# A change to a kernel

A Trainium2 kernel in raw Bass. Each change is traced through the code before it is run; then its result is given, and at the end why.

## The inputs

From the reference program:

~~~python
D_MODEL = 1024
BATCH = 1
SEQ = 256
DEPTH = 2
HEAD_DIM = 64
HEADS_PER_GROUP = 8
DILATION_GROUPS = ((128, 1), (512, 4), (2048, 16))
N_GROUPS = len(DILATION_GROUPS)
N_ATTN_HEADS = N_GROUPS * HEADS_PER_GROUP
QKV_WIDTH = N_ATTN_HEADS * HEAD_DIM
ATTN_OUT = HEADS_PER_GROUP * HEAD_DIM
CONV_WIDTH = D_MODEL
CONV_K = 3
D_FF = ((8 * D_MODEL // 3) + 127) // 128 * 128
IN_WIDTH = 3 * QKV_WIDTH + 3 * CONV_WIDTH + 2 * D_MODEL
NUM_BUCKETS = 32
MAX_DISTANCE = 2048
BLOCK = 128
N_SUB = 3
EPS = 1e-6
NEG_INF = -1e30
DEPTH_2 = 1
CHUNK = 64
N_HEADS = 16
N_KV_HEADS = 4
WINDOW = 128
WINDOW_CHUNKS = WINDOW // CHUNK
N_BUCKETS = 32
MAX_DISTANCE_2 = 128
LRU_WIDTH = D_MODEL
LRU_BLOCKS = 16
LRU_BLOCK = LRU_WIDTH // LRU_BLOCKS
CONV_WIDTH_2 = 4
LRU_C = 8.0
D_FF_2 = 2816
RMS_EPS = 1e-6
Q_W = N_HEADS * HEAD_DIM
KV_W = N_KV_HEADS * HEAD_DIM
IN_W = Q_W + 2 * KV_W + 2 * LRU_WIDTH
N_BRANCHES = 2
NEG_INF_2 = -1e30
_drawn_inputs = setup_inputs
def setup_inputs(seed=0):
    out = dict(first_inputs(seed))
    for name, value in second_inputs(seed + 1).items():
        if name != "x":
            out[name + "_2"] = value
    return out
def setup_inputs(seed=0):
    import zlib
    import numpy as np
    out = dict(_drawn_inputs(seed))
    spreads = {}
    factors = {'rg_a_b_2': 4.374, 'attn_sinks_2': 8.0, 'ffn2_post_g_2': 3.552}
    for name, (base, spread) in spreads.items():
        noise = np.random.default_rng([zlib.crc32(name.encode()), seed]).standard_normal(out[name].shape)
        drawn = base * np.exp(spread * noise) if base else spread * noise
        out[name] = __import__('jax').numpy.asarray(drawn.astype(out[name].dtype))
    for name, factor in factors.items():
        out[name] = (out[name] * factor).astype(out[name].dtype)
    return out
~~~

## The kernel

This version passes the check below. Parts that the changes do not touch are left out, as marked.

~~~python
import math
from contextlib import ExitStack
import concourse.bass as bass
from concourse import mybir
F32 = mybir.dt.float32
F32R = mybir.dt.float32r
ALU = mybir.AluOpType
ACT = mybir.ActivationFunctionType
AX = mybir.AxisListType.X
P = 128
T = 256
D = 1024
KC = D // P
FF = 2816
UC = 256
NG = FF // UC
DEPTH = 2
HD = 64
QKV = 1536
EPS = 1e-6
NEG = -1e30
ADA_UNITS = 3 * D // UC
STAGES = ("ffn", "mix1", "ffn", "ffn", "mix1", "ffn", "ffn", "mix2", "ffn")
UNITS = {"ffn": 3 * NG, "mix1": 48, "mix2": 34}
# ... lines 25 to 30 stand in the diff
V_C = 120
V_CONV = 200
# ... lines 33 to 36 left out
V_BA = 344
V_BX = 352
V_LAM = 360
V_BG = 368
# ... lines 41 to 46 left out
def slot_tables():
    slot, prev, full, last = [], [], [], {}
    raws = [32, 32, 32]
    for s, kind in enumerate(STAGES):
        for k in range(UNITS[kind]):
# ... lines 52 to 58 left out
            last[c] = n
            raws[n % 3] += 32 if is_up(s, k) else 16
# ... lines 61 to 66 stand in the diff
    phases = {0: (0, 8, 1, 8), 2: (3, 0, 3, 9), 3: (3, 9, 4, 8)}
    if s not in phases:
        return [None] * NG, [None] * NG
    p0, u0, p1, u1 = phases[s]
    units = [(p0, u) for u in range(u0, 12 if p1 > p0 else u1)] + [(p1, u) for u in range(u1 if p1 > p0 else 0)]
    twice = (4, 6, 8)[:len(units) - 9]
    units = iter(units)
# ... lines 74 to 95 left out
def build(nc, a, out):
    ctx = ExitStack()
    with ctx:
        def sb(name, shape, dt=F32, where=None):
            return (where or ctx).enter_context(nc.sbuf_tensor(name, shape, dt))
        def sem(name):
            return ctx.enter_context(nc.semaphore(name))
        scr1 = nc.dram_tensor("bias_lines_1", (24, 384), F32, kind="Internal").ap()
        scr2 = nc.dram_tensor("bias_lines_2", (16, 384), F32, kind="Internal").ap()
# ... lines 105 to 108 left out
        nh = sb("nh", [P, KC, T], F32R)
        nl = sb("nl", [P, KC, T], F32R)
        acc = sb("acc", [P, 3 * D])
        cH = sb("cH", [P, KC, T], F32R)
        cL = sb("cL", [P, KC, T], F32R)
        gate_b = sb("gate_b", [P, D])
        f1 = sb("f1", [P, 512])
        f2 = sb("f2", [P, 512])
        f3 = sb("f3", [P, 512])
        cpad = sb("cpad", [P, 2, T + 4])
        oH1 = sb("oH1", [P, 4, T], F32R)
        oL1 = sb("oL1", [P, 4, T], F32R)
        ident = sb("ident", [P, P])
        ones = sb("ones", [P, 1])
        vec = sb("vec", [P, 384])
        cs = sb("cs", [P, KC])
        cwl = sb("cwl", [P, 24])
        z8 = sb("z8", [P, KC])
        eps = sb("eps", [P, 2])
        spare = sb("spare", [P, 1])
        rstd = sb("rstd", [P, len(STAT)])
# ... lines 130 to 138 stand in the diff
        with ExitStack() as r:
            S = sb("S", [P, 2, 768], F32, r)
            pT = sb("pT", [P, 768], F32, r)
            B = sb("B", [P, 2, 768], F32, r)
# ... lines 143 to 166 left out
        with ExitStack() as r:
            oH2 = sb("oH2", [P, KC, T], F32R, r)
            oL2 = sb("oL2", [P, KC, T], F32R, r)
            with ExitStack() as rr:
                q2 = sb("q2", [P, KC, T], F32, rr)
                k2 = sb("k2", [P, 2, T], F32, rr)
                k2s = sb("k2s", [P, 2, T], F32, rr)
                v2 = sb("v2", [P, 2, T], F32, rr)
            with ExitStack() as rr:
                mH2 = sb("mH2", [P, KC, T], F32R, rr)
                mL2 = sb("mL2", [P, KC, T], F32R, rr)
                ya2 = sb("ya2", [P, 512], F32, rr)
                m322 = sb("m322", [P, 512], F32, rr)
        with ExitStack() as r:
            xn_a = sb("xn_a", [P, D], F32, r)
            ub_a = sb("ub_a", [P, KC, P], F32, r)
            sb("pad_a", [P, 2 * D], F32, r)
            final_b = sb("final_b", [P, D], F32, r)
            sb("pad_b", [P, D], F32, r)
# ... lines 186 to 191 stand in the diff
        def gains(A):
            if A < 6:
                return nsc[:, :], modt[:, 0:8]
            g = V_G2 + 16 * (A - 6)
            return vec[:, g:g + 8], None
# ... lines 197 to 201 left out
        PA = ctx.enter_context(nc.psum_tensor("PA", [P, 1024], F32))
        PB = ctx.enter_context(nc.psum_tensor("PB", [P, 1024], F32))
        PC = ctx.enter_context(nc.psum_tensor("PC", [P, 2048], F32))
        prod = [PA[:, 0:512], PA[:, 512:1024], PC[:, 1536:2048]]
        MOD = PB[:, 512:528]
        SC = PC[:, 0:1024]
        PT = PB[:, 0:768]
        OB = PC[:, 1024:1280]
        OT = PC[:, 1280:1536]
        RA = PB[:, 512:1024]
        RX = PC[:, 1536:2048]
# ... lines 213 to 220 left out
        hi_done, lo_done, unit_done = sem("hi_done"), sem("lo_done"), sem("unit_done")
        gu0_done, d_done = sem("gu0_done"), sem("d_done")
        sil_done, h32_done, hT_done = sem("sil_done"), sem("h32_done"), sem("hT_done")
        hH_done, hL_done = sem("hH_done"), sem("hL_done")
        x_in, x_done, sq_done, std_done = sem("x_in"), sem("x_done"), sem("sq_done"), sem("std_done")
        xn_done, tn_done, ua_done, ud_done = sem("xn_done"), sem("tn_done"), sem("ua_done"), sem("ud_done")
        nh_done, nl_done = sem("nh_done"), sem("nl_done")
        mod_done, mods_rdy = sem("mod_done"), sem("mods_rdy")
        gb_full, gate_mm, gate_rdy, fin_full = sem("gb_full"), sem("gate_mm"), sem("gate_rdy"), sem("fin_full")
        v_done = sem("v_done")
        b_full = [sem(f"b_full{i}") for i in range(2)]
        sc_done, lg_done, ex_done, t_done = sem("sc_done"), sem("lg_done"), sem("ex_done"), sem("t_done")
        pt_done, av_done, o_done = sem("pt_done"), sem("av_done"), sem("o_done")
        ot_done, oh_done, ol_done = sem("ot_done"), sem("oh_done"), sem("ol_done")
        cv_act, c32_done, cH_done = sem("cv_act"), sem("c32_done"), sem("cH_done")
        sg_done, m32_done = sem("sg_done"), sem("m32_done")
        mH_done, mL_done = sem("mH_done"), sem("mL_done")
        in_full, rel_full, ones_rdy = sem("in_full"), sem("rel_full"), sem("ones_rdy")
        const_done, rowsT, vec_done, cs_done = sem("const_done"), sem("rowsT"), sem("vec_done"), sem("cs_done")
        lines_mm, lines_sb, lines_out = sem("lines_mm"), sem("lines_sb"), sem("lines_out")
# ... lines 241 to 246 stand in the diff
        wg_v = a["ffn_w_gate"].rearrange("l j (k p) f -> (l j) p k f", p=P)
        wu_v = a["ffn_w_up"].rearrange("l j (k p) f -> (l j) p k f", p=P)
# ... lines 249 to 264 left out
        TAIL2 = [(k, j) for j in range(4) for k in ("ga", "gc", "ya", "yc")]
# ... lines 266 to 274 left out
        BANK1, BANK2 = tail_banks(TAIL1, True), tail_banks(TAIL2, False)
        def parts(block, s):
            if block == 1:
                h = s // 2
                return [(q1, g * 4 + h // 2, (h % 2) * HD, k1, g * 4 + h // 2, g * 512 + h * HD)
                        for g in range(3)]
            hp = s // 2
            kv = hp // 2
            return [(q2, hp, e * HD, k2 if kv % 2 == e else k2s, kv // 2, kv * HD)
                    for e in range(2)]
        def width(s):
            return P if s % 2 == 0 else 2 * P
# ... lines 287 to 293 left out
        def _(sp):
# ... lines 295 to 336 left out
            def tail(s, at, units, srcs, wo, ada):
                for n, (kind, j) in enumerate(units):
                    view, c0, w = srcs[kind]
                    load(BASE[s] + at + n, view[:, :, c0 + j * w:c0 + (j + 1) * w])
                    if ada and 2 <= n <= 12 and n % 2 == 0:
                        load_ada((ada, 5 + n // 2))
                for j in range(4):
                    load(BASE[s] + at + len(units) + j, wo[:, 2 * j:2 * j + 2, :])
# ... lines 345 to 364 left out
            for u in range(8):
# ... lines 366 to 371 left out
                sp.dma_start(raw[:, c, :].rearrange("p (k f) -> p k f", k=KC),
                             ada_v[0][:, :, u * UC:(u + 1) * UC]).then_inc(raw_full[c], 16)
            for l in range(DEPTH):
                ffn(3 * l, wg_v[2 * l], wu_v[2 * l], wd_v[2 * l])
# ... lines 376 to 382 stand in the diff
                  "yc": (wlru_v[0], 0, UC)}, wo2_v[0], None)
# ... lines 384 to 391 left out
        def _(gp):
            gp.memset(ident[:, :], 0.0).then_inc(const_done, 1)
            gp.memset(ones[:, :], 1.0).then_inc(const_done, 1)
            gp.memset(ones_w[:, :], 1.0).then_inc(ones_rdy, 1)
            gp.memset(eps[:, 0:1], EPS).then_inc(const_done, 1)
            gp.memset(eps[:, 1:2], 4 * EPS).then_inc(const_done, 1)
            gp.memset(z8[:, :], 0.0).then_inc(const_done, 1)
            gp.memset(cpad[:, :, 0:4], 0.0).then_inc(const_done, 1)
            gp.wait_ge(const_done, 6)
            gp.memset(relt1[32:33, :], 1.0).then_inc(const_done, 1)
            gp.wait_ge(const_done, 7)
            gp.affine_select(out=ident[:, :], in_=ident[:, :], compare_op=ALU.not_equal, fill=1.0,
                             base=0, pattern=[[-1, P]], channel_multiplier=1).then_inc(const_done, 1)
            def load_gate(s):
                if s:
                    gp.wait_ge(x_done, x_ready(s - 1, 1, 1))
                if s < 6:
                    l, sub = divmod(s, 3)
                    src = a["ada_b"][l:l + 1, sub * 3 * D + 2 * D:sub * 3 * D + 3 * D]
                else:
                    src = a[("ffn1_post_g_2", "mix_post_g_2", "ffn2_post_g_2")[s - 6]]
                gp.dma_start(gate_b[:, :], src.to_broadcast([P, D])).then_inc(gb_full, 16)
            load_gate(0)
# ... lines 415 to 431 stand in the diff
                    load_bias(h, 1, (nl_done, (3 * l + 1) * 8 + 8) if h < 2 else (lg_done, l * STEPS + (2 * h - 2)))
                gp.wait_ge(ol_done, 4 * l + 4)
                gp.memset(ones_w[:, :], 1.0).then_inc(ones_rdy, 1)
                load_gate(3 * l + 2)
                if l == DEPTH - 1:
                    gp.dma_start(final_b[:, :], a["final_g"].rearrange("(o d) -> o d", o=1).to_broadcast([P, D]))\
                        .then_inc(fin_full, 16)
                load_gate(3 * l + 3)
            gp.wait_ge(nl_done, 6 * 8 + 8)
            gp.memset(raw[:, 3, :], 0.0).then_inc(wrg_zero, 1)
            gp.wait_ge(wrg_zero, 1)
            for g, name in enumerate(("rg_a_w_2", "rg_x_w_2")):
                v = a[name].rearrange("l (c e) i j -> (l e) i c j", e=2)
                for e in range(2):
                    gp.dma_start(wrg[e * HD:(e + 1) * HD, g, :, e * HD:(e + 1) * HD], v[e]).then_inc(wrg_full, 16)
# ... lines 447 to 451 left out
        def _(act):
            A = nc.scalar.activation
            def split(n):
                act.wait_ge(raw_full[n % 3], RAW_FULL[n])
                if PREV[n] >= 0:
                    act.wait_ge(unit_done, PREV[n] + 1)
                A(parts_of(n)[0], raw[:, n % 3, :], ACT.Copy).then_inc(hi_done, 1)
            def after(n):
                act.wait_ge(unit_done, n + 1)
# ... lines 461 to 554 left out
            def tick(blk, st0, s0, k, n=4):
                if 1 <= k <= n:
                    s = s0 + k - 1
                    np_, w = len(parts(blk, s)), width(s)
                    act.wait_ge(t_done, st0 + s + 1)
                    if s >= 1:
                        act.wait_ge(av_done, st0 + s)
                    A(pT[:, 0:np_ * w], PT[:, 0:np_ * w], ACT.Copy).then_inc(pt_done, 1)
                if k < n:
                    s = s0 + k
                    np_, w = len(parts(blk, s)), width(s)
                    act.wait_ge(lg_done, st0 + s + 1)
                    if blk == 1:
# ... lines 568 to 576 stand in the diff
                act.wait_ge(ot_done, n + 1)
                A(oH[:, c, :], OT, ACT.Copy).then_inc(oh_done, 1)
            def tail(s, at, units, banks, to_gate, gbias, mH, m32, n0, per_chunk):
                b = BASE[s] + at
                for n, (kind, j) in enumerate(units):
                    if n == 0:
                        per_chunk()
                    after(b + n)
                    if kind in ("ga", "gc"):
                        dst = to_gate(kind, j)
                        if gbias is None:
                            A(dst[:, :], banks[n], ACT.Sigmoid).then_inc(sg_done, 1)
                        else:
                            for m in range(2):
                                c = gbias + (KC if kind == "ga" else 0) + 2 * j + m
                                i = A(dst[:, m * T:(m + 1) * T], banks[n][:, m * T:(m + 1) * T],
                                      ACT.Sigmoid, bias=vec[:, c:c + 1])
                            i.then_inc(sg_done, 1)
                    elif kind == "yc":
                        act.wait_ge(m32_done, n0 + j + 1)
                        A(mH[:, 2 * j:2 * j + 2, :].rearrange("p c t -> p (c t)"), m32[:, :], ACT.Copy)\
                            .then_inc(mH_done, 1)
                    split(b + n + 3)
                A(spare[:, :], eps[:, 0:1], ACT.Sqrt)
                split(b + len(units) + 3)
# ... lines 602 to 705 left out
                change(s + 2, nothing, mixer_behind(s + 3))
# ... lines 707 to 720 stand in the diff
                    A(lt, lw, ACT.Tanh, scale=-1.0)
                    A(ra, lw, ACT.Exp).then_inc(lru_a, 1)
                elif stage == 1:
                    act.wait_ge(lru_v, 6 * j + 3)
                    A(lt, lw, ACT.Sqrt).then_inc(lru_a, 1)
# ... lines 726 to 767 stand in the diff
            change(8, nothing, nothing)
        @block.vector
        def _(dve):
            V = nc.vector
            def split(n):
                dve.wait_ge(hi_done, n + 1)
                h, l = parts_of(n)
                V.tensor_tensor(l, raw[:, n % 3, :], h.bitcast(F32), ALU.subtract).then_inc(lo_done, 1)
            def after(n):
                dve.wait_ge(unit_done, n + 1)
            def ada_unit(col, slot, full, done):
# ... lines 779 to 782 left out
                for k in range(1, KC):
                    dve.drain()
# ... lines 785 to 930 left out
            def tick(blk, st0, s0, k, buse, n=4):
                if k < n:
                    s = s0 + k
# ... lines 934 to 964 stand in the diff
                    if s >= 1:
                        dve.wait_ge(o_done, st0 + s)
                    if blk == 1:
                        V.reciprocal(rinv[:, 0:1], ssum[:, s % 4, 0:1])
                        dve.drain()
                        h, t = s // 2, s % 2
                        V.tensor_scalar(otok[:, (h // 2) % 2, t, (h % 2) * HD:(h % 2 + 1) * HD],
# ... lines 972 to 979 stand in the diff
                        for e in range(2):
                            i = V.tensor_scalar(otok[:, hp % 2, t, e * HD:(e + 1) * HD],
                                                OB[:, (s % 2) * P + e * HD:(s % 2) * P + (e + 1) * HD],
                                                rinv[:, e:e + 1], None, ALU.mult)
                        i.then_inc(o_done, 1)
            def chunk_T(n, c, oH, oL):
                dve.wait_ge(oh_done, n + 1)
                V.tensor_tensor(oL[:, c, :], OT, oH[:, c, :].bitcast(F32), ALU.subtract)\
                    .then_inc(ol_done, 1)
            def tail(s, at, units, banks, to_gate, mH, mL, m32, ya, wide, n0, sg0, per_chunk, ada_):
# ... lines 990 to 1006 left out
                            V.tensor_tensor(ya[:, :], banks[n], to_gate("ga", j)[:, :], ALU.mult)
                    else:
                        dve.wait_ge(sg_done, sgn)
                        V.tensor_tensor(m32[:, :], banks[n], to_gate("gc", j)[:, :], ALU.mult)
# ... lines 1011 to 1131 left out
            for l in range(DEPTH):
                s = 3 * l
                ffn_change(s, ffn(s, 2 * l, small_terms if l == 0 else None), lambda: split(BASE[s + 1] + 2))
# ... lines 1135 to 1153 stand in the diff
                    for m in range(2):
                        i = V.tensor_scalar(lw[:, m * T:(m + 1) * T], ra[:, m * T:(m + 1) * T],
                                            lamk[:, 0, 2 * j + m:2 * j + m + 1], None, ALU.mult)
                    i.then_inc(lru_v, 1)
                    V.tensor_tensor(ig, ig, xc, ALU.mult).then_inc(lru_v, 1)
                elif stage == 1:
                    dve.wait_ge(lru_a, 3 * j + 2)
# ... lines 1161 to 1167 stand in the diff
                    for m in range(2):
                        V.tensor_tensor_scan(lw[:, m * T:(m + 1) * T], ra[:, m * T:(m + 1) * T],
                                             lt[:, m * T:(m + 1) * T], 0.0, ALU.mult, ALU.add)
# ... lines 1171 to 1182 stand in the diff
                    V.tensor_scalar(xc[:, m * T:(m + 1) * T], cpad[:, m, 1:1 + T],
                                    vec[:, V_CONV2 + c:V_CONV2 + c + 1], vec[:, V_CONVB2 + c:V_CONVB2 + c + 1],
                                    ALU.mult, ALU.add)
                for tap in (1, 2, 3):
                    dve.drain()
                    for m in range(2):
                        c = V_CONV2 + 8 * tap + 2 * j + m
# ... lines 1190 to 1220 stand in the diff
        def _(pe):
            MM = nc.tensor.matmul
            def arrive(n):
                pe.wait_ge(lo_done, n + 1)
            def mm3(o, n, c0, w, xh, xl, first, last):
                wh, wl = parts_of(n)
                MM(o, wh[:, c0:c0 + w], xl, start=first, stop=False, skip_group_check=True)
                MM(o, wl[:, c0:c0 + w], xh, start=False, stop=False, skip_group_check=True)
                return MM(o, wh[:, c0:c0 + w], xh, start=False, stop=last, skip_group_check=True)
# ... lines 1230 to 1243 left out
            def unit(n, o, xh, xl, nk=KC, cw=UC):
                arrive(n)
                for m in range(cw // P):
                    i = half(n, o, m, xh, xl, nk, cw)
                i.then_inc(unit_done, 1)
# ... lines 1249 to 1345 left out
            def tick(blk, st0, s0, k, v, taken=None, n=4):
                if k < n:
                    s = s0 + k
                    w = width(s)
# ... lines 1350 to 1356 stand in the diff
                if 1 <= k <= n:
                    s = s0 + k - 1
# ... lines 1359 to 1366 stand in the diff
                    pe.wait_ge(pt_done, st0 + s + 1)
                    if s >= 1:
                        pe.wait_ge(o_done, st0 + s)
                    if taken is not None:
                        pe.wait_ge(ol_done, taken)
                    nb = width(s) // P
                    ps = parts(blk, s)
                    for g in range(len(ps)):
                        for kb in range(nb):
                            lone = blk == 2
                            c0 = (s % 2) * P + (g * HD if lone else 0)
# ... lines 1378 to 1382 left out
            def chunk_T(n, ring, o_need):
                pe.wait_ge(o_done, o_need)
                if n is not None:
                    pe.wait_ge(ol_done, n)
# ... lines 1387 to 1393 stand in the diff
                        first_unit(k, banks[n])
                    elif kind in ("ga", "gc"):
                        unit(k, banks[n], nh, nl)
# ... lines 1397 to 1402 stand in the diff
                b = BASE[s] + UNITS[STAGES[s]] - 4
                def part(j, t):
                    arrive(b + j)
# ... lines 1406 to 1413 left out
                    if t:
                        m.then_inc(unit_done, 1)
# ... lines 1416 to 1454 left out
            def mixer(s, l):
# ... lines 1456 to 1491 left out
                def first_unit(k, o):
# ... lines 1493 to 1502 left out
            def values2(t, Aq):
                arrive(b)
                for k in range(KC):
                    need(Aq, t, k)
                    m = tok3(prod[0][:, t * UC:(t + 1) * UC], b, k * UC, UC, tile_of(nh, k, t), tile_of(nl, k, t),
                             k == 0, k == KC - 1)
                return m
# ... lines 1510 to 1554 stand in the diff
    def bucket1(dist):
# ... lines 1556 to 1587 left out
~~~

## The check

Each version is built for the chip and then run in the instruction-level simulator with its race detector on. The run must end, and the outputs must be finite and agree with the reference within bounds. A version can fail by a data race, a semaphore race, a deadlock, NaN or inf, wrong values, a read of memory that it has not written, or a refusal by the build. The simulator fills memory that was never written with NaN and refuses most reads of bytes that still belong to an earlier tile. The race detector takes semaphore waits and drains, with what follows from them, as order. Queue order serves between TensorE's matmuls and transposes, except in the row-tile case below; on another engine it does not order a compute instruction's write after an earlier compute instruction's read, whatever the distance. It also counts as data races, when nothing orders them, two engines on one PSUM bank and 32-partition quadrant, reads included; two matmuls from different row tiles of one tiling mode into one bank and quadrant; and two Pool instructions in which different Q7 cores both read or both write the same 16 partitions, the cores being counted from each operand's start partition. A wait on an engine's compute instruction covers its earlier compute instructions. Most reads of SBUF or PSUM bytes last written under another tensor's name are refused, padding included.

## Change 1, to the kernel above

~~~diff
--- before.py
+++ after.py
@@ -25,6 +25,8 @@
 BASE = [sum(UNITS[k] for k in STAGES[:s]) for s in range(len(STAGES))]
 NORMS = len(STAGES)
 STEPS = 16
+SPREAD = ("c", "q", "g", "c", "q", "g", "c", "q", "g", "c", "g", "ga", "gc")
+CONV_AT, SIG_AT = (2, 8, 14, 20), (6, 12, 18, 23)
 TAIL_AT1, TAIL_AT2 = 30, 14
 V_ADA = 0
 V_NORM = 72
@@ -61,6 +63,8 @@
             full.append(raws[n % 3])
     return slot, prev, full
 SLOT, PREV, RAW_FULL = slot_tables()
+def tick_of(hu):
+    return None if hu % 3 == 2 else hu - (hu + 1) // 3
 def ada_no(p, u):
     return u - 8 if p == 0 else 4 + (p - 1) * ADA_UNITS + u
 def ffn_ada(s):
@@ -130,9 +134,7 @@
         negm = sb("negm", [P, 4, 2])
         ssum = sb("ssum", [P, 4, 2])
         rinv = sb("rinv", [P, 2])
-        nsink = sb("nsink", [P, 16])
-        esk = sb("esk", [P, 4, 2])
-        sgap = sb("sgap", [P, 4, 2])
+        sinks = sb("sinks", [P, 16])
         lamk = sb("lamk", [P, 6, KC])
         def hid(v, i):
             return v[:, 2 * (i % 2):2 * (i % 2) + 2, :]
@@ -186,6 +188,11 @@
             xn_b = sb("xn_b", [P, D], F32, r)
             ub_b = sb("ub_b", [P, KC, P], F32, r)
         xc, gl, ra, ig, lt, lw = (acc[:, i * 512:(i + 1) * 512] for i in range(6))
+        S2 = S[:, :, 0:2 * 257]
+        B2 = B[:, :, 0:2 * 257].rearrange("p r (g n) -> p r g n", g=2)
+        def logits2(s):
+            w = width(s) + 1
+            return S2[:, s % 2, 0:2 * w].rearrange("p (g n) -> p g n", g=2)
         wrg = raw[:, 3, :].rearrange("p (g c f) -> p g c f", g=2, c=KC)
         def norm_tiles(A):
             return (xn_a, ub_a) if A in (1, 4, 7, 8) else (xn_b, ub_b)
@@ -241,6 +248,7 @@
         xc_done, rg_mm, gl_done = sem("xc_done"), sem("rg_mm"), sem("gl_done")
         lru_a, lru_v = sem("lru_a"), sem("lru_v")
         wrg_zero, wrg_full, sink_full = sem("wrg_zero"), sem("wrg_full"), sem("sink_full")
+        b_rdy, kq_done, ks_done, cp_done = sem("b_rdy"), sem("kq_done"), sem("ks_done"), sem("cp_done")
         lam_a, lam_v = sem("lam_a"), sem("lam_v")
         out_full = sem("out_full")
         ada_v = a["ada_w"].rearrange("l (k p) f -> l p k f", p=P)
@@ -376,7 +384,7 @@
                 mixer(3 * l + 1, l)
                 ffn(3 * l + 2, wg_v[2 * l + 1], wu_v[2 * l + 1], wd_v[2 * l + 1])
             ffn(6, *[v[0] for v in ffn2_v[0]])
-            for n, c in enumerate([5, 0, 1, 2, 3, 4, 6, 10, 7, 11, 8, 12, 9, 13]):
+            for n, c in enumerate([5, 4, 0, 6, 1, 10, 7, 2, 11, 8, 3, 12, 9, 13]):
                 load(BASE[7] + n, win2_v[0][:, :, c * UC:(c + 1) * UC])
             tail(7, TAIL_AT2, TAIL2,
                  {"ga": (wgate2_v[0], D, UC), "ya": (wao2_v[0], 0, UC), "gc": (wgate2_v[0], 0, UC),
@@ -415,17 +423,27 @@
             gp.wait_ge(lines_sb, 1)
             gp.dma_start(scr1.rearrange("(g h) n -> h g n", g=3), lines[0:8, 0:3, :]).then_inc(lines_out, 16)
             gp.dma_start(scr2[:, :], lines[0:16, 3, :]).then_inc(lines_out, 16)
-            gp.dma_start(nsink[:, :], a["attn_sinks_2"].to_broadcast([P, 16])).then_inc(sink_full, 16)
+            gp.dma_start(sinks[:, :], a["attn_sinks_2"].to_broadcast([P, 16])).then_inc(sink_full, 16)
             gp.wait_ge(lines_out, 32)
             def load_bias(n, block_, free):
                 gp.wait_ge(*free)
                 if block_ == 1:
                     src = bass.AP(scr1.tensor, n * 384, [[1, P], [8 * 384, 3], [1, 256]])
                     dst = B[:, n % 2, :].rearrange("p (g n) -> p g n", g=3)
-                else:
-                    src = bass.AP(scr2.tensor, 2 * n * 384, [[1, P], [384, 2], [1, 256]])
-                    dst = B[:, n % 2, 0:512].rearrange("p (g n) -> p g n", g=2)
-                gp.dma_start(dst, src).then_inc(b_full[n % 2], 16)
+                    gp.dma_start(dst, src).then_inc(b_full[n % 2], 16)
+                    return
+                src = bass.AP(scr2.tensor, 2 * n * 384, [[1, P], [384, 2], [1, 256]])
+                gp.dma_start(B2[:, n % 2, :, 1:257], src).then_inc(b_full[n % 2], 16)
+                if n == 0:
+                    gp.wait_ge(sink_full, 16)
+                if n:
+                    gp.wait_ge(b_rdy, 3 * n)
+                gp.tensor_copy(B2[:, n % 2, :, 0], sinks[:, 2 * n:2 * n + 2]).then_inc(b_rdy, 1)
+                gp.wait_ge(b_full[n % 2], (8 + n // 2 + 1) * 16)
+                gp.wait_ge(b_rdy, 3 * n + 1)
+                gp.memset(B2[0:64, n % 2, :, 1:65], NEG).then_inc(b_rdy, 1)
+                gp.wait_ge(b_rdy, 3 * n + 2)
+                gp.memset(B2[64:128, n % 2, :, 193:257], NEG).then_inc(b_rdy, 1)
             for l in range(DEPTH):
                 load_gate(3 * l + 1)
                 for h in range(8):
@@ -568,9 +586,8 @@
                         A(S[:, s % 2, 0:np_ * w], S[:, s % 2, 0:np_ * w], ACT.Exp,
                           bias=negm[:, s % 4, 0:1], accum_out=ssum[:, s % 4, 0:1]).then_inc(ex_done, 1)
                     else:
-                        A(esk[:, s % 4, :], sgap[:, s % 4, :], ACT.Exp)
                         for e in range(2):
-                            i = A(S[:, s % 2, e * w:(e + 1) * w], S[:, s % 2, e * w:(e + 1) * w], ACT.Exp,
+                            i = A(logits2(s)[:, e, :], logits2(s)[:, e, :], ACT.Exp,
                                   bias=negm[:, s % 4, e:e + 1], accum_out=ssum[:, s % 4, e:e + 1])
                         i.then_inc(ex_done, 1)
             def chunk_T(n, c, oH):
@@ -707,14 +724,32 @@
             ffn(6, 4)
             change(6, nothing, lambda: split(BASE[7] + 2))
             b = BASE[7]
-            for n in range(6):
-                after(b + n)
-                if n == 5:
-                    A(k2[:, :, :].rearrange("p c t -> p (c t)"), prod[2], ACT.Copy).then_inc(cv_act, 1)
-                elif n:
-                    A(q2[:, 2 * n - 2:2 * n, :].rearrange("p c t -> p (c t)"), prod[n % 3], ACT.Copy,
-                      scale=HD ** -0.5)
-                split(b + n + 3)
+            split(b + 3)
+            after(b + 1)
+            A(k2[:, :, :].rearrange("p c t -> p (c t)"), prod[1], ACT.Copy).then_inc(kq_done, 1)
+            split(b + 4)
+            def queries(j, o):
+                A(q2[:, 2 * j:2 * j + 2, :].rearrange("p c t -> p (c t)"), o, ACT.Copy, scale=HD ** -0.5)\
+                    .then_inc(kq_done, 1)
+            after(b + 2)
+            queries(0, prod[2])
+            split(b + 5)
+            def gate2(dst, kind, j, o):
+                for m in range(2):
+                    c = V_BG + (KC if kind == "ga" else 0) + 2 * j + m
+                    i = A(dst[:, m * T:(m + 1) * T], o[:, m * T:(m + 1) * T], ACT.Sigmoid, bias=vec[:, c:c + 1])
+                i.then_inc(sg_done, 1)
+            def recurrent_gates(j):
+                act.wait_ge(rg_mm, j + 1)
+                if j:
+                    act.wait_ge(lru_v, 6 * j)
+                for m in range(2):
+                    c = 2 * j + m
+                    A(ra[:, m * T:(m + 1) * T], RA[:, m * T:(m + 1) * T], ACT.Sigmoid,
+                      bias=vec[:, V_BA + c:V_BA + c + 1])
+                    g = A(ig[:, m * T:(m + 1) * T], RX[:, m * T:(m + 1) * T], ACT.Sigmoid,
+                          bias=vec[:, V_BX + c:V_BX + c + 1])
+                g.then_inc(lru_a, 1)
             def lru(j, stage):
                 if stage == 0:
                     act.wait_ge(lru_v, 6 * j + 1)
@@ -726,42 +761,41 @@
                 else:
                     act.wait_ge(lru_v, 6 * j + 5)
                     A(cH[:, 2 * j:2 * j + 2, :].rearrange("p c t -> p (c t)"), lw, ACT.Copy).then_inc(cH_done, 1)
-            for t in range(STEPS):
-                j, i = divmod(t, 4)
-                n = 6 + 2 * j
-                if j and i in (0, 2):
-                    chunk_T(8 + t // 2 - 2, t // 2 - 2, oH2)
-                tick(2, 32, 0, t, STEPS)
-                if j and i < 3:
-                    lru(j - 1, i)
-                if i == 1:
-                    after(b + n)
-                    split(b + n + 3)
-                if i == 3:
-                    after(b + n + 1)
-                    if j:
-                        act.wait_ge(lru_v, 6 * j - 1)
-                    A(gl, prod[1], ACT.Gelu_apprx_tanh).then_inc(gl_done, 1)
-                    split(b + n + 4)
-                    act.wait_ge(rg_mm, j + 1)
-                    if j:
-                        act.wait_ge(lru_v, 6 * j)
-                    for m in range(2):
-                        c = 2 * j + m
-                        A(ra[:, m * T:(m + 1) * T], RA[:, m * T:(m + 1) * T], ACT.Sigmoid,
-                          bias=vec[:, V_BA + c:V_BA + c + 1])
-                        g = A(ig[:, m * T:(m + 1) * T], RX[:, m * T:(m + 1) * T], ACT.Sigmoid,
-                              bias=vec[:, V_BX + c:V_BX + c + 1])
-                    g.then_inc(lru_a, 1)
+            def gelu(j):
+                after(b + 3 + (2, 5, 8, 10)[j])
+                if j:
+                    act.wait_ge(lru_v, 6 * j - 1)
+                A(gl, prod[(1, 0, 1, 1)[j]], ACT.Gelu_apprx_tanh).then_inc(gl_done, 1)
+            for hu in range(2 * len(SPREAD)):
+                t, u = tick_of(hu), hu // 2 - 1
+                if t is not None:
+                    if t % 2 == 0 and t >= 4:
+                        chunk_T(8 + t // 2 - 2, t // 2 - 2, oH2)
+                    tick(2, 32, 0, t, STEPS)
+                for j in range(4):
+                    if hu == SIG_AT[j]:
+                        gelu(j)
+                        recurrent_gates(j)
+                    if hu == SIG_AT[j] + (2 if j < 3 else 1):
+                        lru(j, 0)
+                    if hu == SIG_AT[j] + (3 if j < 3 else 2):
+                        lru(j, 1)
+                    if j < 3 and hu == SIG_AT[j] + 4:
+                        lru(j, 2)
+                if hu % 2 == 0 and u >= 0:
+                    after(b + 3 + u)
+                    if SPREAD[u] == "q":
+                        queries(u // 3 + 1, prod[(u + 1) % 2])
+                    elif SPREAD[u] == "ga":
+                        gate2(f1, "ga", 0, prod[0])
+                    split(b + 6 + u)
             def last_chunks():
-                chunk_T(8 + 6, 6, oH2)
-                tick(2, 32, 0, STEPS, STEPS)
-                lru(3, 0)
-                tick(2, 32, 0, STEPS + 1, STEPS)
+                after(b + 15)
+                gate2(f2, "gc", 0, prod[1])
+                split(b + 18)
                 chunk_T(8 + 7, 7, oH2)
-                lru(3, 1)
                 lru(3, 2)
-            tail(7, TAIL_AT2, TAIL2, BANK2, lambda kind, j: f1 if kind == "ga" else f2, V_BG,
+            tail(7, TAIL_AT2 + 2, TAIL2[2:], BANK2[2:], lambda kind, j: f1 if kind == "ga" else f2, V_BG,
                  mH2, m322, 8, last_chunks)
             change(7, wo_between(7), mixer_behind(8))
             ffn(8, 5)
@@ -934,31 +968,26 @@
                     pr, w = len(parts(blk, s)), width(s)
                     h = s // 2
                     dve.wait_ge(sc_done, st0 + s + 1)
-                    if s % 2 == 0:
+                    if s % 2 == 0 and blk == 1:
                         dve.wait_ge(b_full[h % 2], (buse + h // 2 + 1) * 16)
+                    elif s % 2 == 0:
+                        dve.wait_ge(b_rdy, 3 * h + 3)
                     if s >= 2:
                         dve.wait_ge(t_done, st0 + s - 1)
-                    L = S[:, s % 2, 0:pr * w].rearrange("p (g n) -> p g n", g=pr)
-                    b = B[:, h % 2, 0:pr * 256].rearrange("p (g n) -> p g n", g=pr)
-                    if blk == 2 and s % 2 == 0:
-                        V.memset(b[0:64, :, 0:64], NEG)
-                        V.memset(b[64:128, :, 192:256], NEG)
+                    if blk == 1:
+                        L = S[:, s % 2, 0:pr * w].rearrange("p (g n) -> p g n", g=pr)
+                        b = B[:, h % 2, 0:pr * 256].rearrange("p (g n) -> p g n", g=pr)
+                        V.tensor_tensor(L, SC[:, 0:pr * w].rearrange("p (g n) -> p g n", g=pr),
+                                        b[:, :, ::-1] if w == 256 else b[:, :, 127::-1], ALU.add)
                         dve.drain()
-                    sc = SC[:, 0:pr * w].rearrange("p (g n) -> p g n", g=pr) if blk == 1 \
-                        else SC.rearrange("p (g n) -> p g n", g=2)[:, :, 0:w]
-                    V.tensor_tensor(L, sc,
-                                    b[:, :, ::-1] if w == 256 else b[:, :, 127::-1], ALU.add)
-                    dve.drain()
-                    if blk == 1:
                         V.reduce_max(negm[:, s % 4, 0:1], S[:, s % 2, 0:pr * w], AX, negate=True)\
                             .then_inc(lg_done, 1)
                     else:
-                        V.reduce_max(negm[:, s % 4, :], L, AX, negate=True)
+                        b = B2[:, h % 2]
+                        V.tensor_tensor(logits2(s), SC.rearrange("p (g n) -> p g n", g=2)[:, :, 256 - w:257],
+                                        b[:, :, ::-1] if w == 256 else b[:, :, w::-1], ALU.add)
                         dve.drain()
-                        V.tensor_tensor(negm[:, s % 4, :], negm[:, s % 4, :], nsink[:, 2 * h:2 * h + 2], ALU.min)
-                        dve.drain()
-                        V.tensor_tensor(sgap[:, s % 4, :], negm[:, s % 4, :], nsink[:, 2 * h:2 * h + 2],
-                                        ALU.subtract).then_inc(lg_done, 1)
+                        V.reduce_max(negm[:, s % 4, :], logits2(s), AX, negate=True).then_inc(lg_done, 1)
                 if 2 <= k:
                     s = s0 + k - 2
                     dve.wait_ge(av_done, st0 + s + 1)
@@ -972,8 +1001,6 @@
                                         OB[:, (s % 2) * P:(s % 2) * P + HD], rinv[:, 0:1], None, ALU.mult)\
                             .then_inc(o_done, 1)
                     else:
-                        V.tensor_tensor(ssum[:, s % 4, :], ssum[:, s % 4, :], esk[:, s % 4, :], ALU.add)
-                        dve.drain()
                         V.reciprocal(rinv[:, :], ssum[:, s % 4, :])
                         dve.drain()
                         hp, t = s // 2, s % 2
@@ -1135,19 +1162,17 @@
                 mixer(s + 1, l)
                 wo_change(s + 1, lambda: split(BASE[s + 2] + 2))
                 ffn_change(s + 2, ffn(s + 2, 2 * l + 1), lambda: split(BASE[s + 3] + 2))
-            dve.wait_ge(sink_full, 16)
-            V.tensor_scalar(nsink[:, :], nsink[:, :], -1.0, None, ALU.mult)
             ffn_change(6, ffn(6, 4), lambda: split(BASE[7] + 2))
             b = BASE[7]
-            for n in range(6):
-                if n == 0:
-                    after(b)
-                    V.tensor_copy(v2[:, :, :], prod[0].rearrange("p (t f) -> p t f", t=2))
-                if n == 5:
-                    dve.wait_ge(cv_act, 4 * 2 * 2 + 1)
-                    V.tensor_copy(k2s[0:64, :, :], k2[64:128, :, :])
-                    V.tensor_copy(k2s[64:128, :, :], k2[0:64, :, :])
-                split(b + n + 3)
+            after(b)
+            V.tensor_copy(v2[:, :, :], prod[0].rearrange("p (t f) -> p t f", t=2))
+            V.memset(SC.rearrange("p (g n) -> p g n", g=2)[:, :, 256:257], 0.0)
+            split(b + 3)
+            dve.wait_ge(kq_done, 1)
+            V.tensor_copy(k2s[0:64, :, :], k2[64:128, :, :])
+            V.tensor_copy(k2s[64:128, :, :], k2[0:64, :, :]).then_inc(ks_done, 1)
+            split(b + 4)
+            split(b + 5)
             def lru(j, stage):
                 if stage == 0:
                     dve.wait_ge(lru_a, 3 * j + 1)
@@ -1161,7 +1186,7 @@
                     V.tensor_tensor(lw, ra, ra, ALU.mult)
                     dve.drain()
                     V.scalar_tensor_tensor(lw, lw, 1.0, lt, ALU.add, ALU.mult).then_inc(lru_v, 1)
-                else:
+                elif stage == 2:
                     dve.wait_ge(lru_a, 3 * j + 3)
                     V.tensor_tensor(lt, lt, ig, ALU.mult).then_inc(lru_v, 1)
                     dve.drain()
@@ -1171,12 +1196,14 @@
                     dve.drain()
                     dve.wait_ge(gl_done, j + 1)
                     V.tensor_tensor(lw, lw, gl, ALU.mult).then_inc(lru_v, 1)
+                else:
                     dve.wait_ge(cH_done, 8 + j + 1)
                     V.tensor_tensor(cL[:, 2 * j:2 * j + 2, :].rearrange("p c t -> p (c t)"), lw,
                                     cH[:, 2 * j:2 * j + 2, :].rearrange("p c t -> p (c t)").bitcast(F32),
                                     ALU.subtract).then_inc(lru_v, 1)
             def conv2(j):
-                V.tensor_copy(cpad[:, :, 4:], prod[0].rearrange("p (c t) -> p c t", c=2))
+                after(b + 3 + 3 * j)
+                V.tensor_copy(cpad[:, :, 4:], prod[1 - j % 2].rearrange("p (c t) -> p c t", c=2)).then_inc(cp_done, 1)
                 dve.drain()
                 for m in range(2):
                     c = 2 * j + m
@@ -1190,31 +1217,32 @@
                         i = V.scalar_tensor_tensor(xc[:, m * T:(m + 1) * T], cpad[:, m, 1 + tap:1 + tap + T],
                                                    vec[:, c:c + 1], xc[:, m * T:(m + 1) * T], ALU.mult, ALU.add)
                 i.then_inc(xc_done, 1)
-            for t in range(STEPS):
-                j, i = divmod(t, 4)
-                n = 6 + 2 * j
-                if j and i in (0, 2):
-                    chunk_T(8 + t // 2 - 2, t // 2 - 2, oH2, oL2)
-                tick(2, 32, 0, t, 8, STEPS)
-                if j and i < 3:
-                    lru(j - 1, i)
-                if i == 1:
-                    after(b + n)
-                    conv2(j)
-                if i == 2:
-                    split(b + n + 3)
-                if i == 3:
-                    split(b + n + 4)
+            for hu in range(2 * len(SPREAD)):
+                t, u = tick_of(hu), (hu - 3) // 2
+                if t is not None:
+                    if t % 2 == 0 and t >= 4:
+                        chunk_T(8 + t // 2 - 2, t // 2 - 2, oH2, oL2)
+                    tick(2, 32, 0, t, 8, STEPS)
+                for j in range(4):
+                    if hu == CONV_AT[j]:
+                        conv2(j)
+                    if hu == SIG_AT[j] + 1:
+                        lru(j, 0)
+                    if hu == SIG_AT[j] + (3 if j < 3 else 2):
+                        lru(j, 1)
+                    if j < 3 and hu == SIG_AT[j] + 4:
+                        lru(j, 2)
+                    if j < 3 and hu == SIG_AT[j] + 5:
+                        lru(j, 3)
+                if hu % 2 == 1 and u >= 0:
+                    split(b + 6 + u)
             def last_chunks():
-                chunk_T(8 + 6, 6, oH2, oL2)
-                tick(2, 32, 0, STEPS, 8, STEPS)
-                lru(3, 0)
-                tick(2, 32, 0, STEPS + 1, 8, STEPS)
+                lru(3, 2)
                 chunk_T(8 + 7, 7, oH2, oL2)
-                lru(3, 1)
-                lru(3, 2)
-            tail(7, TAIL_AT2, TAIL2, BANK2, lambda kind, j: f1 if kind == "ga" else f2,
-                 mH2, mL2, m322, ya2, False, 8, 16, last_chunks, None)
+                split(b + 18)
+                lru(3, 3)
+            tail(7, TAIL_AT2 + 2, TAIL2[2:], BANK2[2:], lambda kind, j: f1 if kind == "ga" else f2,
+                 mH2, mL2, m322, ya2, False, 8, 18, last_chunks, None)
             wo_change(7, lambda: split(BASE[8] + 2))
             ffn_change(8, ffn(8, 5), nothing)
         @block.tensor
@@ -1350,7 +1378,7 @@
                     if s >= 1:
                         pe.wait_ge(lg_done, st0 + s)
                     for g, (qt, qc, p0, kt, kc, _) in enumerate(parts(blk, s)):
-                        c0 = g * w if blk == 1 else g * 512
+                        c0 = g * w if blk == 1 else g * 512 + 256 - w
                         i = MM(SC[:, c0:c0 + w], qt[p0:p0 + HD, qc, (s % 2) * P:(s % 2 + 1) * P],
                                kt[p0:p0 + HD, kc, 0:w], start=True, stop=True, skip_group_check=True)
                     i.then_inc(sc_done, 1)
@@ -1359,8 +1387,10 @@
                     pe.wait_ge(ex_done, st0 + s + 1)
                     if s >= 1:
                         pe.wait_ge(pt_done, st0 + s)
-                    for b in range(len(parts(blk, s)) * width(s) // P):
-                        i = nc.tensor.transpose(PT[:, b * P:(b + 1) * P], S[:, s % 2, b * P:(b + 1) * P], ident[:, :])
+                    nb = width(s) // P
+                    for b in range(len(parts(blk, s)) * nb):
+                        c0 = b * P if blk == 1 else b // nb * (width(s) + 1) + b % nb * P
+                        i = nc.tensor.transpose(PT[:, b * P:(b + 1) * P], S[:, s % 2, c0:c0 + P], ident[:, :])
                     i.then_inc(t_done, 1)
                 if 2 <= k:
                     s = s0 + k - 2
@@ -1387,7 +1417,7 @@
                 for t in range(2):
                     i = nc.tensor.transpose(OT[:, t * P:(t + 1) * P], otok[:, ring, t, :], ident[:, :])
                 i.then_inc(ot_done, 1)
-            def tail(s, at, units, banks, oH, oL, wide_, first_unit, nka, taken):
+            def tail(s, at, units, banks, oH, oL, wide_, first_unit, nka, taken, first_yc=None):
                 for n, (kind, j) in enumerate(units):
                     k = BASE[s] + at + n
                     if n == 0:
@@ -1397,6 +1427,8 @@
                     elif kind == "ya":
                         pe.wait_ge(ol_done, taken)
                         unit(k, banks[n], oH, oL, nk=nka, cw=512 if wide_ else UC)
+                    elif j == 0 and first_yc is not None:
+                        first_yc(k, banks[n])
                     else:
                         unit(k, banks[n], cH, cL)
             def out_proj(s, mH, mL, n0):
@@ -1510,45 +1542,71 @@
             values2(0, 7)
             turn_x(7, 1)
             values2(1, 7).then_inc(unit_done, 1)
-            for n in range(1, 6):
-                unit(b + n, prod[n % 3], nh, nl)
-            def step2(t, o, k, m):
-                c = t // 2 - 2
-                turn = t % 2 == 0 and c >= 0
+            unit(b + 1, prod[1], nh, nl)
+            unit(b + 2, prod[2], nh, nl)
+            def bank_free(u):
+                if u == 0:
+                    pe.wait_ge(kq_done, 1)
+                elif SPREAD[u - 2] == "c":
+                    pe.wait_ge(cp_done, (u - 2) // 3 + 1)
+                elif SPREAD[u - 2] == "q":
+                    pe.wait_ge(kq_done, (u - 2) // 3 + 3)
+                elif SPREAD[u - 2] == "g":
+                    pe.wait_ge(gl_done, (u - 2) // 3 + 1 if u < 12 else 4)
+            for hu in range(2 * len(SPREAD)):
+                u, m = divmod(hu, 2)
+                t, k, o = tick_of(hu), b + 3 + u, prod[(u + 1) % 2]
+                c = t // 2 - 2 if t is not None and t % 2 == 0 and t >= 4 else None
+                if m == 0:
+                    arrive(k)
+                    if u != 1:
+                        bank_free(u)
                 for kk in range(KC):
-                    if kk == KC // 2 and turn:
+                    if kk == KC // 2 and c is not None:
                         chunk_T(8 + c if c else None, c % 2, 32 + 2 * c + 2)
                     i = mm3(o[:, m * T:(m + 1) * T], k, kk * UC + m * P, P, nh[:, kk, :], nl[:, kk, :],
                             kk == 0, kk == KC - 1)
                 if m == 1:
                     i.then_inc(unit_done, 1)
-                tick(2, 32, 0, t, v2, 8 + c + 1 if turn else None, STEPS)
-            for t in range(STEPS):
-                j, i = divmod(t, 4)
-                n, u = 6 + 2 * j, i // 2
-                if t == 0:
-                    arrive(b + n + 2)
-                if i % 2 == 0:
-                    arrive(b + n + u)
-                if i == 2 and j:
-                    pe.wait_ge(gl_done, j)
-                step2(t, prod[u], b + n + u, i % 2)
-                if i == 3:
-                    if j == 0:
-                        pe.wait_ge(wrg_full, 4 * 16)
-                    pe.wait_ge(xc_done, j + 1)
-                    for m in range(2):
-                        MM(RA[:, m * T:(m + 1) * T], wrg[:, 0, 2 * j + m, :], xc[:, m * T:(m + 1) * T],
-                           start=True, stop=True, skip_group_check=True)
-                        g = MM(RX[:, m * T:(m + 1) * T], wrg[:, 1, 2 * j + m, :], xc[:, m * T:(m + 1) * T],
+                if t is not None:
+                    if t == 0:
+                        pe.wait_ge(ks_done, 1)
+                    if t < STEPS and t % 4 == 0:
+                        pe.wait_ge(kq_done, 2 + t // 4)
+                    tick(2, 32, 0, t, v2, 8 + c + 1 if c is not None else None, STEPS)
+                for j in range(4):
+                    if hu == CONV_AT[j] + 1:
+                        if j == 0:
+                            pe.wait_ge(wrg_full, 4 * 16)
+                        pe.wait_ge(xc_done, j + 1)
+                        for e in range(2):
+                            MM(RA[:, e * T:(e + 1) * T], wrg[:, 0, 2 * j + e, :], xc[:, e * T:(e + 1) * T],
                                start=True, stop=True, skip_group_check=True)
-                    g.then_inc(rg_mm, 1)
+                            g = MM(RX[:, e * T:(e + 1) * T], wrg[:, 1, 2 * j + e, :], xc[:, e * T:(e + 1) * T],
+                                   start=True, stop=True, skip_group_check=True)
+                        g.then_inc(rg_mm, 1)
             def first_unit(k, o):
                 arrive(k)
+                pe.wait_ge(ol_done, 15)
                 for m in range(2):
-                    step2(STEPS + m, o, k, m)
-                chunk_T(8 + 7, 1, 32 + STEPS)
-            tail(7, TAIL_AT2, TAIL2, BANK2, oH2, oL2, False, first_unit, KC, 16)
+                    for kk in range(KC):
+                        if m == 0 and kk == 3:
+                            chunk_T(8 + 7, 1, 32 + STEPS)
+                        if m == 0 and kk == KC - 1:
+                            pe.wait_ge(ol_done, 16)
+                        i = mm3(o[:, m * T:(m + 1) * T], k, kk * UC + m * P, P, oH2[:, kk, :], oL2[:, kk, :],
+                                kk == 0, kk == KC - 1)
+                i.then_inc(unit_done, 1)
+            def first_recurrent(k, o):
+                arrive(k)
+                for m in range(2):
+                    for kk in range(KC):
+                        if m == 0 and kk == 6:
+                            pe.wait_ge(lru_v, 6 * 4)
+                        i = mm3(o[:, m * T:(m + 1) * T], k, kk * UC + m * P, P, cH[:, kk, :], cL[:, kk, :],
+                                kk == 0, kk == KC - 1)
+                i.then_inc(unit_done, 1)
+            tail(7, TAIL_AT2 + 2, TAIL2[2:], BANK2[2:], oH2, oL2, False, first_unit, KC, 16, first_recurrent)
             out_proj(7, mH2, mL2, 8)
             ffn(8, 5)
 def _bias_tables(np):
~~~

### Trace

1. Hunks in order.
- Constants `SPREAD`, `CONV_AT`, `SIG_AT`, then `tick_of`.
- `nsink`/`esk`/`sgap` become `sinks`. New views `S2`, `B2`, `logits2`.
- Semaphores `b_rdy`, `kq_done`, `ks_done`, `cp_done`.
- SP: stage-7 weight order.
- Pool: `load_bias` for block 2 adds a sink column and two NEG memsets.
- ACT: exp over w+1 columns; the stage-7 loop runs by `hu`.
- DVE: bias add and max over w+1 columns, sink arithmetic removed, stage-7 loop.
- PE: score offset, transpose offset, `bank_free`, `first_unit`, `first_recurrent`, tail entered two units later.

2. Does the sink column line up? `SC` splits into two 512-wide banks. Scores go to `g * 512 + 256 - w`, so they occupy 0..255 (w=256) or 128..255 (w=128) of each bank. Column 256 is zeroed by `V.memset(SC...[:, :, 256:257], 0.0)`, fp32, which VectorE may write to PSUM. DVE reads `256 - w:257`, w+1 columns. `b[:, :, ::-1]` yields bias indices 256..1 and then index 0, the sink; `w::-1` yields 128..0. The old masks 0:64 and 192:256 become 1:65 and 193:257, shifted by the same one. Maximum and `accum_out` now include the sink, replacing `min` with `nsink` and the added `esk`. The numbers agree.

3. Who writes column 256 before the read, and does PE touch those banks meanwhile? The memset precedes the k2s copies on DVE. PE waits `ks_done` 1 before tick 0's score matmul, and between unit b and that tick it uses `prod[1]`, `prod[2]` and `prod[1]` again, none of them in SC. The Trainium skill's PSUM page says `first_mm` clears bits, not data, so the zero survives every later score matmul. Closed.

4. Sizes: `S2` and `B2` take 514 of 768 columns. Transposes read `b // nb * (w+1) + b % nb * P`: for w=256, offsets 0, 128, 257, 385, skipping column 256. `PT` gets at most 512 columns, bank 0 of PB, so `RA` in bank 1 is untouched.

5. Pool bias. For n=0: DMA to 1:257, wait `sink_full`, copy column 0 (b_rdy 1), wait `b_full[0]` 144 and b_rdy 1, memset (2), wait 2, memset (3). For n=1 the copy waits b_rdy 3. Could Q7 cores collide, since the memset at partition 64 counts its cores from 64? Every pair is separated by a `b_rdy` wait, and the GPSIMD page asks for exactly a producer-semaphore wait there. DVE waits `3 * h + 3`. Slot reuse rests on `free`, whose call is left out; it already guarded the DMA onto the same slot, and copy and memsets follow that wait. `b_full` per parity: 8 earlier loads, then `8 + n // 2 + 1`, which agrees.

6. Weight order: b=5 (V), b+1=4 (K), b+2=0 (Q0), then 6, 1, 10, 7, 2, 11, 8, 3, 12, 9, 13: c q g c q g c q g c g, matching `SPREAD` 0..10. u=11, 12 are units b+14, b+15, the tail's first `ga` and `gc`. `tick_of`: hu 0,1,3,4 → 0,1,2,3; hu 24,25 → 16,17. All 18 ticks appear.

7. Banks by u: `prod[(u+1)%2]`. Readers: conv2 j at u=0,3,6,9 → banks 1,0,1,0 = `1 - j % 2`; gelu at u=2,5,8,10 → 1,0,1,1. Is each overwrite guarded?
- u=0 waits kq 1 (K copied).
- u=1 has no call, but PE already waited `ks_done` at hu=0, which follows the v2 copy.
- u=2 cp 1; u=3 kq 3; u=4 gl 1; u=7 gl 2; u=9 kq 5; u=10 gl 3; u=11 cp 4; u=12 gl 4.
RX shares `prod[2]`: query 0 reads it before kq 2, awaited at t=0; RX is first written at hu=3.

8. Queries: chunk j serves steps 4j..4j+3. Waits at t=0,4,8,12 are kq 2,3,4,5; ACT issues them before the loop and at hu 4, 10, 16, before PE's hu 6, 12, 18. No cycle.

9. Recurrent chain. `lru_v` is awaited at 6j+1, +3 and +5 by ACT, and 6j+6 closes a group; `lru_a` makes three per j. j=0: conv at DVE hu 2 (unit done PE hu 1), RG matmul hu 3, ACT sigmoid hu 6, lru at 7..11. j=2 ends at DVE hu 23 with lru(2,3), which ACT's `recurrent_gates(3)` at hu 23 awaits as lru_v 18; lru(2,3) needs cH_done from ACT hu 22. No cycle. Does conv2(j+1) overwrite `xc` after the DVE read in lru(j,0)? A `dve.drain()` stands after the cpad copy. PE's read of `xc` is covered through rg_mm, ACT and lru_a.

10. The removed `ssum` add carried a drain before `reciprocal` rewrites `rinv`. Is the write ordered after the earlier read, notably ticks 16 and 17 with no first half? `dve.wait_ge(o_done, st0 + s)` precedes it: for s=15 it awaits 47, the increment of s=14's last `tensor_scalar`. That line orders it.

11. Tail entry. ACT splits b+3..b+17 by hu 24, then b+18 in `last_chunks`; tail starts b+19 and ends at 16+14+3=33 of 34 units. DVE splits match. `first_unit` waits ol_done 15, given by DVE at hu 24 after ACT's chunk, itself after `recurrent_gates(3)`; hence RX reads are over. The contents of `BANK2` are left out, as are DVE tail's `sgn` lines; 16+2=18 gates are complete before the first `ya`. Weight splits b+17 and b+18 follow the `ga` and `gc` reads, so a rotation of three remains guarded.

12. End chain: DVE lru(3,2), then chunk 15, whose ot_done comes from PE at kk=3; PE waits ol_done 16 only at kk=7, where chunk 7 is first read. `first_recurrent` reads cH 6,7 from kk=6 after lru_v 24, which DVE gives in lru(3,3) after ACT's lru(3,2). Chunks 0..5 follow from ol_done 16. `f1` and `f2` are written after the stage-6 work. Each wait is met.

13. No fault appears in the printed lines. The riskiest access is the alternation of `prod[0]` and `prod[1]`; `bank_free` with `ks_done` at hu=0 closes it. Remaining doubt lies in the omitted tail lines. The forecast is a pass.

Verdict before the run: it passes the check (chance of passing: 82 in 100).

### Result

The version passed the check. It also gave the right result on a Trainium2 chip.

## Why change 1 passed

A near version failed with a data race:

~~~text
RaceCondition: Serialization hazard (Pool instruction with Q7 core 4 writing SBUF partitions 64-79 then Pool instruction with Q7 core 0 writing SBUF partitions 64-79): the earlier instruction is Pool instruction #51 and engine Pool is only synchronized with Pool instructions through #44 when the current instruction issues; two Q7 cores both reading, or both writing, the same 16 SBUF partitions at the same time can corrupt data and hang the Pool engine (seen on trn2 hardware). Make the Pool engine wait for the earlier instruction's completion before it issues the current one.
Earlier instruction:
[cut]
~~~

From that version to this one:

~~~diff
--- before.py
+++ after.py
@@ -437,7 +437,11 @@
                 if n == 0:
                     gp.wait_ge(sink_full, 16)
+                if n:
+                    gp.wait_ge(b_rdy, 3 * n)
                 gp.tensor_copy(B2[:, n % 2, :, 0], sinks[:, 2 * n:2 * n + 2]).then_inc(b_rdy, 1)
                 gp.wait_ge(b_full[n % 2], (8 + n // 2 + 1) * 16)
+                gp.wait_ge(b_rdy, 3 * n + 1)
                 gp.memset(B2[0:64, n % 2, :, 1:65], NEG).then_inc(b_rdy, 1)
+                gp.wait_ge(b_rdy, 3 * n + 2)
                 gp.memset(B2[64:128, n % 2, :, 193:257], NEG).then_inc(b_rdy, 1)
             for l in range(DEPTH):
@@ -1414,5 +1418,5 @@
                     i = nc.tensor.transpose(OT[:, t * P:(t + 1) * P], otok[:, ring, t, :], ident[:, :])
                 i.then_inc(ot_done, 1)
-            def tail(s, at, units, banks, oH, oL, wide_, first_unit, nka, taken):
+            def tail(s, at, units, banks, oH, oL, wide_, first_unit, nka, taken, first_yc=None):
                 for n, (kind, j) in enumerate(units):
                     k = BASE[s] + at + n
@@ -1424,4 +1428,6 @@
                         pe.wait_ge(ol_done, taken)
                         unit(k, banks[n], oH, oL, nk=nka, cw=512 if wide_ else UC)
+                    elif j == 0 and first_yc is not None:
+                        first_yc(k, banks[n])
                     else:
                         unit(k, banks[n], cH, cL)
@@ -1592,5 +1598,14 @@
                                 kk == 0, kk == KC - 1)
                 i.then_inc(unit_done, 1)
-            tail(7, TAIL_AT2 + 2, TAIL2[2:], BANK2[2:], oH2, oL2, False, first_unit, KC, 16)
+            def first_recurrent(k, o):
+                arrive(k)
+                for m in range(2):
+                    for kk in range(KC):
+                        if m == 0 and kk == 6:
+                            pe.wait_ge(lru_v, 6 * 4)
+                        i = mm3(o[:, m * T:(m + 1) * T], k, kk * UC + m * P, P, cH[:, kk, :], cL[:, kk, :],
+                                kk == 0, kk == KC - 1)
+                i.then_inc(unit_done, 1)
+            tail(7, TAIL_AT2 + 2, TAIL2[2:], BANK2[2:], oH2, oL2, False, first_unit, KC, 16, first_recurrent)
             out_proj(7, mH2, mL2, 8)
             ffn(8, 5)
~~~

The tightest place is the Pool sequence in `load_bias`. `gp.tensor_copy(B2[:, n % 2, :, 0], ...)` starts at partition 0, so core 4 writes partitions 64-79. `gp.memset(B2[64:128, n % 2, :, 193:257], NEG)` starts at 64, so core 0 writes the same partitions. Different columns do not help: the deciding rule, from the check and the message, is that two Q7 cores may not both write the same 16 partitions without a wait between them.

The near version lacked the three `b_rdy` waits of the hunk. Its `b_full` wait covers the DMA, not the copy. The message's order, core 4 and then core 0 on 64-79, fits that copy and that memset, likely of one `n`; the message as printed names no lines.

Here `gp.wait_ge(b_rdy, 3 * n + 2)` stands before the second memset. It is met only once the copy and the first memset have incremented. The reverse pair, that memset and the next copy, is closed by `gp.wait_ge(b_rdy, 3 * n)`; what the near version does there beyond its first failure is not run. The first memset uses cores 0 to 3 on their own partitions, as the copy does.

The passing run on the chip agrees; the near version on a chip is not run.

The trace in hindsight. The forecast was right, and step 5 decided it: it asked whether the cores of a memset starting at 64 collide with others and closed it with the `b_rdy` waits, which the near run confirms. One citation there is false: "the GPSIMD page asks for exactly a producer-semaphore wait there". That page's warning is about a Pool instruction reading partitions that a different core wrote; the write-against-write rule comes from the check and the message. The counts of bank, tick and semaphore values in steps 4 and 6 to 12 recount correctly. Step 5 left the block-2 calls' `free` to unseen lines, and step 11 left `BANK2` and `sgn` there; the pass settles those doubts for this version. Step 13 ranked the `prod` banks as riskiest, while the near run broke on Pool.

To carry over. When work moves to Pool as several instructions on one buffer, count the Q7 cores from each operand's start partition, and require a completion wait or an explicit drain between any two in which different cores both read or both write the same 16 partitions, even when the columns differ.
